# A change to a kernel

A Trainium2 kernel in raw Bass. Each change is traced through the code before it is run; then its result is given, and at the end why.

## The inputs

From the reference program:

~~~python
D_MODEL = 1024
BATCH = 1
SEQ = 256
DEPTH = 2
PLE_DIM = 256
N_EVEN = (DEPTH + 1) // 2
N_ODD = DEPTH // 2
DA_HEADS = 4
DA_HEAD_DIM = 64
DA_V_DIM = 2 * DA_HEAD_DIM
DA_QK_WIDTH = DA_HEADS * 2 * DA_HEAD_DIM
DA_WIDTH = DA_HEADS * DA_V_DIM
ROPE_THETA = 500000.0
ROT_DIM = DA_HEAD_DIM // 4
Q_BLOCK = 128
SC_WIDTH = 512
SC_WIDTH_CONV = 3
EVEN_IN_WIDTH = 3 * DA_QK_WIDTH // 2 * 2 // 2 * 0 + DA_QK_WIDTH * 2 + DA_WIDTH + 3 * SC_WIDTH
GM_WIDTH = D_MODEL
GM_GROUPS = 8
GM_GROUP_CH = GM_WIDTH // GM_GROUPS
GM_CHUNK = 128
D_FF = 2816
N_EXPERTS = 8
TOP_K = 2
MOE_BLOCK = 256
RMS_EPS = 1e-6
LN_EPS = 1e-5
HEAD_DIM = 64
D_MIX = D_MODEL
N_MIXERS = 4
N_GROUP_HEADS = D_MIX // (N_MIXERS * HEAD_DIM)
QB = 128
NEG = -1e30
TINY = 1e-30
BIG = 1e9
SWA_HEADS = N_GROUP_HEADS
SWA_KV_HEADS = 2
SWA_WINDOW = 128
MLA_HEADS = N_GROUP_HEADS
MLA_Q_RANK = 3 * D_MODEL // 16
MLA_KV_RANK = D_MODEL // 8
MLA_NOPE = 64
MLA_ROPE = 32
MLA_V = 64
ROPE_THETA_2 = 10000.0
NSA_CMP_LEN = 32
def setup_inputs(seed=0):
    out = dict(first_inputs(seed))
    for name, value in second_inputs(seed + 1).items():
        if name != "x":
            out[name + "_2"] = value
    return out
def setup_inputs(seed=0):
    import zlib
    import numpy as np
    out = dict(_drawn_inputs(seed))
    spreads = {}
    factors = {'ln_ple': 3.44,
     'c_ln_b': 4.944,
     'norm_mix_g_2': 8.0,
     'norm_mlp_g_2': 4.542,
     'b_ada_2': 2.674,
     'swa_sinks_2': 28.112,
     'mla_q_norm_g_2': 8.0,
     'mla_kv_norm_g_2': 8.0,
     'nsa_cmp_pos_k_2': 8.0,
     'nsa_cmp_pos_v_2': 31.15,
     'nsa_cmp_k_w1_2': 4.334,
     'nsa_cmp_k_w2_2': 4.198,
     'final_norm_g_2': 8.293}
    for name, (base, spread) in spreads.items():
        noise = np.random.default_rng([zlib.crc32(name.encode()), seed]).standard_normal(out[name].shape)
        drawn = base * np.exp(spread * noise) if base else spread * noise
        out[name] = jnp.asarray(drawn.astype(out[name].dtype))
    for name, factor in factors.items():
        out[name] = (out[name] * factor).astype(out[name].dtype)
    return out
~~~

## The kernel

This version passes the check below. Parts that the changes do not touch are left out, as marked.

~~~python
import math
from contextlib import ExitStack
import numpy as np
import concourse.bass as bass
from concourse import mybir
F32 = mybir.dt.float32
F32R = mybir.dt.float32r
I32 = mybir.dt.int32
U32 = mybir.dt.uint32
ALU = mybir.AluOpType
ACT = mybir.ActivationFunctionType
AX = mybir.AxisListType
P = 128
D = 1024
S = 256
KT = D // P
QB = S // P
BANK = 512
SLOT = 2048
HALF = SLOT // 2
RING = 6
# ... lines 22 to 24 left out
NE = 8
# ... lines 26 to 28 left out
NCMP = S // 16 - 1
# ... lines 30 to 42 left out
IN_BANK = (0, 1, 2, 3, 2, 3, 2)
TAIL = 8
# ... lines 45 to 57 left out
B_IN, B_V, B_SMALL, B_CMP, B_OUT, B_MLP = 0, 3, 9, 10, 12, 16
# ... lines 59 to 62 left out
def stream_order():
# ... lines 64 to 66 left out
    for n in range(SLOTS):
        if n in hosts:
            host, first, put = hosts[n], n, 0
        if host is not None:
            l, count = host
# ... lines 72 to 88 left out
def buffers_of_halves():
    moe = range(2 * W_MOE, 2 * W_PLE1)
    buffer = [(m - moe.start) % MOE_PAIRS if m in moe else m % PAIRS for m in range(2 * SLOTS)]
    held, before = {}, []
# ... lines 93 to 97 left out
def reach(done):
    m = done
    while m < 2 * SLOTS and BEFORE[m] < done:
        m += 1
    return m
# ... lines 103 to 132 left out
NORMS = ["mix0", "ffn0", "ple0", "mix1", "ffn1", "ple1", "b0mix", "b0mlp", "b1mix", "b1mlp"]
def attention_groups(block_layer):
# ... lines 135 to 142 stand in the diff
    return 2 * (u % 2) + u // 2 if kind in ("moba", "nsac", "nsas", "nsaw") else u
GROUP_BASE = [0, 4, 16]
# ... lines 145 to 148 left out
def build(nc, a, out):
    stream, consts, pos, c_in_row, lam_in, ln_rows, w_s, sinks, bada_rows, fin_row, x_in = (
        a[n] for n in ("stream", "consts", "pos", "c", "lam", "ln_rows", "w_s", "sinks", "bada_rows", "fin_row", "x"))
    with ExitStack() as ctx:
        def sb(name, shape, dt=F32):
            return ctx.enter_context(nc.sbuf_tensor(name, shape, dt))
        def sem(name):
            return ctx.enter_context(nc.semaphore(name))
        ps = ctx.enter_context(nc.psum_tensor("ps", [P, 8, BANK], F32))
# ... lines 158 to 160 left out
        x_hi = sb("x_hi", [P, KT, S], F32R)
        x_lo = sb("x_lo", [P, KT, S], F32R)
# ... lines 163 to 166 left out
        rows = sb("rows", [P, QB, D])
        ff = sb("ff", [P, 3, BANK])
        arena = sb("arena", [P, 8192])
        grow = sb("grow", [P, 2, D])
# ... lines 171 to 194 left out
        gate = sb("gate", [P, QB, NE + 1])
        most = sb("most", [P, 8])
        most_i = sb("most_i", [P, 1], I32)
# ... lines 198 to 203 stand in the diff
        ident = col("ident")
        zqk = arena[:, 0:2048].rearrange("p (t s) -> p t s", s=S)
# ... lines 206 to 238 left out
        score = nc.alloc_sbuf_tensor_at("score", [P, 2, 4, S + 1], F32, offset=score_at)
# ... lines 240 to 250 left out
        def bank(b, n=1):
            return ps[:, b:b + n, :].rearrange("p b n -> p (b n)")
# ... lines 253 to 255 left out
        half_done = sem("half_done")
# ... lines 257 to 272 left out
        first_rows = sem("first_rows")
# ... lines 274 to 288 left out
        scores_ready = sem("scores_ready")
        max_ready = sem("max_ready")
# ... lines 291 to 294 left out
        mixed_kept = sem("mixed_kept")
        heads_ready = sem("heads_ready")
        catT_ready = sem("catT_ready")
        catT_hi = sem("catT_hi")
        catT_kept = sem("catT_kept")
# ... lines 300 to 386 left out
        def _(sp):
# ... lines 388 to 404 left out
            for t in range(QB):
                sp.wait_ge(out_ready, t + 1)
                sp.dma_start(out[t * P:(t + 1) * P, :], rows[:, t, :]).then_inc(out_done, 16)
            sp.wait_ge(out_done, 16 * QB)
        @block.tensor
        def _(pe):
            def half_slot(m, shape):
                pe.wait_ge(lo_ready, m + 1)
                return [w.rearrange("p (k n) -> p k n", k=shape) for w in half_buffer(m)]
# ... lines 414 to 418 left out
            def keep_warm(n, b):
                for _ in range(n):
                    pe.matmul(ps[:, b, :], x_hi[:, 6, 0:P], x_lo[:, 4:6, :].rearrange("p a s -> p (a s)"),
                              start=True, stop=True)
            def rowsT(k):
                def turn(t, f):
                    at = ps[:, 4 + f // 2, (f % 2) * S + t * P:(f % 2) * S + (t + 1) * P]
                    c = slice(f * P, (f + 1) * P)
                    return pe.transpose(at, (resid if k == 6 or k in RAW else rows)[:, t, c], ident)
                def scaled(n):
                    if k in RAW:
                        pe.wait_ge(resid_ready, 4 * (k - 1) + 1 + n)
# ... lines 431 to 437 stand in the diff
                scaled(2)
                for f in range(KT):
# ... lines 440 to 456 left out
            def feature_tile(m, b, i):
# ... lines 458 to 462 left out
                last.then_inc(half_done, 1)
# ... lines 464 to 469 left out
            row_end = [None]
            def row_tile(m, lhs, b0, start, stop):
                w = half_slot(m, 1)
                for t in range(QB):
                    row_part(w, t, lhs, b0, start, stop)
                    if t == 1:
                        row_end[0].then_inc(half_done, 1)
            def row_part(w, t, lhs, b0, start, stop):
                for h in range(2):
                    row_end[0] = product(ps[:, b0 + 2 * t + h, :], [v[:, t * P:(t + 1) * P] for v in lhs],
                                            [v[:, 0, h * BANK:(h + 1) * BANK] for v in w], start, stop)
            def last_rows(m, lhs, b0, start):
                w = []
                for t in range(QB):
                    for n in range(len(lhs)):
# ... lines 485 to 487 left out
                        if t == 1:
                            row_end[0].then_inc(half_done, 1)
                    if t == 0:
                        row_end[0].then_inc(first_rows, 1)
            def cat_of_heads(v, k):
                return v[:, k // 2, k % 2 * S:(k % 2 + 1) * S]
            def row_product(n0, b0, branch=False, at_four=None):
                whole = KT - 3 if branch else KT
                for k in range(whole):
                    if k == 4 and at_four is not None:
                        at_four()
                    x_tile(k)
                    lhs = (x_hi[:, k, :], x_lo[:, k, :])
                    if at_four is not None and k < 4:
                        lhs = (cat_of_heads(h_hi, k), cat_of_heads(h_lo, k))
                    row_tile(2 * n0 + k, lhs, b0, k == 0, k == KT - 1)
                if branch:
                    last_rows(2 * n0 + whole, [(x_hi[:, k, :], x_lo[:, k, :]) for k in range(whole, KT)], b0, False)
            def value_rows(n0, b0=4, between=None):
                for k in range(KT):
# ... lines 508 to 514 left out
                    if k % 2:
                        last.then_inc(half_done, 1)
            def cat_transpose(tiles_):
                for t in range(QB):
                    for half in range(tiles_ // 4):
                        for i in range(4):
                            f = 4 * half + i
                            last = pe.transpose(ps[:, 4 + 2 * t + half, i * P:(i + 1) * P],
                                                rows[:, t, f * P:(f + 1) * P], ident)
                        last.then_inc(catT_ready, 1)
            def attention_parts(layer):
                groups = attention_groups(layer)
                base = GROUP_BASE[0 if layer is None else layer + 1]
# ... lines 528 to 538 stand in the diff
                        if kind == "diff":
                            r, h = 64 * (u // 2), 2 * hg + u % 2
                            q, k = zqk[r:r + 64, h, qs], zqk[r:r + 64, 4 + h, 0:kw]
                        elif kind == "swa":
                            r = 64 * (u // 2)
                            q, k = zT[r:r + 64, T_SWAQ + u % 2, qs], zT[r:r + 64, T_SWAK, 0:kw]
                        elif kind == "moba":
                            r = 64 * (u // 2)
                            q, k = zT[r:r + 64, T_MOBQ + u % 2, qs], zT[r:r + 64, T_MOBK + u % 2, 0:kw]
                        elif kind == "mla":
                            q, k = qm[:, u, qs], km[:, u, 0:kw]
                        else:
                            r = 64 * (u // 2)
# ... lines 552 to 559 stand in the diff
                    g = base + i
                    pe.wait_ge(exp_ready, g + 1)
                    pe.wait_ge(probT_kept, g)
                    nkb = 1 if kind == "nsac" else qb + 1
                    kp = NCMP if kind == "nsac" else P
                    for u in range(4):
# ... lines 566 to 572 stand in the diff
                    g = base + i
                    pe.wait_ge(probT_kept, g + 1)
                    if layer is not None:
                        if i >= 1:
                            pe.wait_ge(mixed_kept, g)
                    elif i >= 2:
                        pe.wait_ge(mixed_kept, g - 1)
                    nkb = 1 if kind == "nsac" else qb + 1
                    kp = NCMP if kind == "nsac" else P
                    vw = P if kind == "diff" else 64
                    for u in range(4):
                        o = head_of(kind, u)
                        for kb in range(nkb):
                            if kind == "diff":
                                h = 2 * hg + u % 2
                                v = v1[:, kb, h * P:(h + 1) * P]
                            elif kind == "swa":
                                v = v2[:, kb, (o // 2) * 64:(o // 2) * 64 + 64]
                            elif kind == "nsas":
                                v = v2[:, kb, 128:192]
                            elif kind == "nsaw":
                                v = v2[:, kb, 192:256]
                            elif kind == "moba":
                                v = v2[:, kb, 256 + o * 64:256 + o * 64 + 64]
                            elif kind == "mla":
                                v = vm[:, kb, o * 64:o * 64 + 64]
                            else:
                                v = vcmp[0:kp, :]
                            last = pe.matmul(ps[:, mix_bank(layer, g), o * vw:(o + 1) * vw],
                                             probT[0:kp, g % 2, u * nkb + kb, :], v,
# ... lines 603 to 619 stand in the diff
                for s, b in enumerate(banks):
                    for i in range(2):
                        feature_tile(2 * (n + s) + i, b, i)
            def down(n, j, ready, first, final):
# ... lines 624 to 662 left out
            scores, transposes, mix = attention_parts(None)
# ... lines 664 to 681 left out
            pe.wait_ge(catT_kept, 2)
            row_product(W_OUT0, 4, branch=True, at_four=lambda: pe.wait_ge(conv_ready, 1))
            rowsT(1)
            swiglu(W_FFN0)
            def ple(layer, n0):
                row_product(n0, 0)
                pe.wait_ge(ple_split, layer + 1)
# ... lines 689 to 911 left out
            for l in range(2):
# ... lines 913 to 944 left out
                def mla_queries():
# ... lines 946 to 953 left out
                    last.then_inc(half_done, 1)
# ... lines 955 to 962 left out
                def mla_values():
# ... lines 964 to 969 left out
                    last.then_inc(half_done, 1)
# ... lines 971 to 979 left out
                def compress(which, h):
# ... lines 981 to 988 left out
                    last.then_inc(half_done, 1)
# ... lines 990 to 1001 left out
                dense = [(lambda: in_tile(4, (0,)), lambda: in_tile(4, (1,))),
# ... lines 1003 to 1005 left out
                         (mla_values, lambda: compress(0, 0)),
# ... lines 1007 to 1013 stand in the diff
                for i, (first, second) in enumerate(dense):
                    first()
                    if i == 1:
                        pe.wait_ge(projT_kept, job0 + 5)
# ... lines 1018 to 1034 stand in the diff
                    return step0 + j + 1
                n = n0 + B_MLP
# ... lines 1037 to 1044 left out
        def _(dve):
# ... lines 1046 to 1051 left out
            def fold(slot):
                l, q = slot // ADA_SLOTS, PLACE["ada", slot]
                dve.wait_ge(landed[q % RING], 16 * (q // RING + 1))
                for h in range(2):
                    i = 2 * (slot % ADA_SLOTS) + h
                    src = ring[:, q % RING, h * HALF:(h + 1) * HALF]
# ... lines 1058 to 1073 left out
            def split_to(m_end):
                for m in range(split_at[0], min(m_end, split_end[0])):
                    if m % 2 == 0:
                        for slot in ada_before(m // 2):
                            fold(slot)
                    dve.wait_ge(hi_ready, m + 1)
                    a = m % 2 * HALF
                    hi, lo = half_buffer(m)
                    q = PLACE["work", m // 2]
                    dve.tensor_tensor(lo, ring[:, q % RING, a:a + HALF], hi.bitcast(F32), ALU.subtract)\
                        .then_inc(lo_ready, 1)
                    split_at[0] = m + 1
            def slots_done(n):
                split_to(reach(2 * n))
                dve.wait_ge(half_done, 2 * n)
# ... lines 1089 to 1092 left out
            def root(src, n, scale, eps):
                dve.tensor_scalar(stat[:, 0:n], src, scale, eps, ALU.mult, ALU.add).then_inc(root_asked, 1)
# ... lines 1095 to 1124 left out
            def scale(k, t):
# ... lines 1126 to 1129 left out
                else:
                    r = stat[:, 2 * t + 1:2 * t + 2] if k == 6 else stat[:, t:t + 1]
                    src, dst = (rows, resid) if k == 6 else (resid, rows)
# ... lines 1133 to 1140 left out
                    for c in [slice(0, D)] if t == 0 else [slice(0, BANK), slice(BANK, D)]:
                        dve.tensor_scalar(dst[:, t, c], src[:, t, c], r, None, ALU.mult).then_inc(rows_scaled, 1)
            def norm(k, gain, shift=None, next_half=None, before=None, between=None, early=False):
# ... lines 1144 to 1166 left out
                for f in range(KT):
                    for ahead_ in turns.get(f, ()):
                        modulate(ahead_)
                    dve.wait_ge(normed_hi, KT * NORM_AT[k] + (f + 1 if shift is not None else f // 2 * 2 + 2))
                    hi = x_hi[:, f, :].bitcast(F32)
                    if shift is not None:
# ... lines 1173 to 1176 left out
                        ins = dve.tensor_tensor(x_lo[:, f, :], xT[:, f, :], hi, ALU.subtract)
                    else:
                        ins = dve.scalar_tensor_tensor(out=x_lo[:, f, :], in0=ps[:, 4 + f // 2, (f % 2) * S:(f % 2 + 1) * S],
                                                       scalar=gain[:, f:f + 1], in1=hi, op0=ALU.mult, op1=ALU.subtract)
                    ins.then_inc(normed, 1)
# ... lines 1182 to 1188 stand in the diff
                    if t == 0:
# ... lines 1190 to 1196 stand in the diff
                    soon = gate is None or first_half
                    if t == 0:
                        dve.tensor_tensor(resid[:, t, :], resid[:, t, :], src, ALU.add).then_inc(resid_ready, 2)
                        if first_half:
                            split_to(2 * end + first_half)
                    if t == (0 if soon else 1) and k not in RAW:
                        ask_root(k, 0)
                    if t == 1:
                        for h in range(2):
                            c = slice(h * BANK, (h + 1) * BANK)
                            dve.tensor_tensor(resid[:, t, c], resid[:, t, c], src[:, c], ALU.add)\
                                .then_inc(resid_ready, 1)
                if k not in RAW:
                    scale(k, 0)
# ... lines 1211 to 1213 left out
            def attention_parts(layer):
                groups = attention_groups(layer)
                base = GROUP_BASE[0 if layer is None else layer + 1]
                def soften(i):
# ... lines 1218 to 1227 stand in the diff
                                        nsink[:, layer, :])
                    if kind in ("diff", "mla"):
                        table = col("causal", qb * S, kw)
                    else:
                        table = {"swa": col("window", qb * S, kw), "nsac": col("nsac", qb * NCMP, NCMP)}\
                            .get(kind, col("alibi", qb * S, kw))
                    for u in range(4):
                        o = head_of(kind, u)
                        slope = SLOPES[{"swa": 0, "moba": 2}.get(kind, 1) + 3 * o]
                        scale = {"mla": 96.0 ** -0.5, "diff": 0.125}.get(kind, slope)
# ... lines 1238 to 1244 stand in the diff
                    kind, qb, hg = groups[i]
                    g = base + i
# ... lines 1247 to 1251 left out
                    src = ps[:, mix_bank(layer, g), 0:4 * w].rearrange("p (u n) -> p u n", u=4)
# ... lines 1253 to 1261 left out
                    if kind.startswith("nsa"):
                        b = "csw".index(kind[3])
                        if (kind, qb) == ("nsas", 0):
                            dve.wait_ge(gates_ready, layer + 1)
# ... lines 1266 to 1276 left out
                                link(ins)
                    else:
# ... lines 1279 to 1292 stand in the diff
            hids = [0]
            def hidden(j, ready, done, paired):
# ... lines 1295 to 1306 left out
            def keep_heads(gain):
                for t in range(QB):
                    dve.wait_ge(catT_hi, t + 1)
                    hi, lo = (v[:, :, :].rearrange("p a (b s) -> p (a b) s", b=2)[:, :, t * P:(t + 1) * P]
                              for v in (h_hi, h_lo))
                    dve.scalar_tensor_tensor(out=lo, in0=ps[:, 4 + 2 * t, :].rearrange("p (f s) -> p f s", f=4),
                                             scalar=gain, in1=hi.bitcast(F32), op0=ALU.mult, op1=ALU.subtract)\
                        .then_inc(catT_kept, 1)
            def keep_gated(t):
                for half in range(2):
                    dve.wait_ge(catT_hi, 2 + 2 * t + half + 1)
                    at = slice(None), slice(4 * half, 4 * half + 4), slice(t * P, (t + 1) * P)
                    dve.tensor_tensor(x_lo[at], ps[:, 2 * t + half, :].rearrange("p (f s) -> p f s", f=4),
                                      x_hi[at].bitcast(F32), ALU.subtract).then_inc(catT_kept, 1)
            def keep_cat(count, before, gain=None):
                for n in range(count):
                    dve.wait_ge(catT_hi, before + n + 1)
                    t, h = (n, 0) if count == 2 else (n // 2, n % 2)
                    at = slice(None), slice(4 * h, 4 * h + 4), slice(t * P, (t + 1) * P)
                    src = ps[:, 4 + 2 * t + h, :].rearrange("p (f s) -> p f s", f=4)
                    hi = x_hi[at].bitcast(F32)
                    if gain is None:
                        ins = dve.tensor_tensor(x_lo[at], src, hi, ALU.subtract)
                    else:
# ... lines 1331 to 1336 stand in the diff
                dve.tensor_tensor(ada[:, c], ada_sums[:, c], col("bada", 32 * l + 16 * i, 16), ALU.add)\
                    .then_inc(ada_taken, 1)
# ... lines 1339 to 1389 left out
            def table(v):
# ... lines 1391 to 1711 left out
            for l in range(2):
# ... lines 1713 to 1773 left out
                def rope_queries():
                    dve.wait_ge(mlarot_ready, 2 * l + 2)
                    tmp = scratch[:, 0:4 * S].rearrange("p (h s) -> p h s", h=4)
                    link(dve.tensor_tensor(tmp, bank(2, 2).rearrange("p (h s) -> p h s", h=4), rep(sm, 4), ALU.mult))
# ... lines 1778 to 1784 stand in the diff
                    split_to(reach(h0 + STEP_HALVES[i][0]))
                    if i >= 1:
                        finish(i - 1)
                    soften(i + 1)
# ... lines 1789 to 1800 stand in the diff
                    hidden(j, lambda j: base + j + 1, n0 + B_MLP + mlp_up(j) + 1, False)
                if l == 1:
                    dve.wait_ge(fin_in, 32)
                add_branch(8 + 2 * l, n0 + B_ALL, grow[:, 1, :])
# ... lines 1805 to 1807 left out
        def _(act):
# ... lines 1809 to 1814 left out
            def split_to(m_end):
                for m in range(split_at[0], min(m_end, split_end[0])):
                    q, a = PLACE["work", m // 2], m % 2 * HALF
                    act.wait_ge(landed[q % RING], 16 * (q // RING + 1))
                    if BEFORE[m] >= 0:
                        act.wait_ge(half_done, BEFORE[m] + 1)
                    act.activation(half_buffer(m)[0], ring[:, q % RING, a:a + HALF], ACT.Copy).then_inc(hi_ready, 1)
                    split_at[0] = m + 1
            def slots_done(n):
                split_to(reach(2 * n))
                act.wait_ge(half_done, 2 * n)
            def square(src, junk, n):
                act.activation(junk, src, ACT.Square, accum_out=stat[:, n:n + 1]).then_inc(squared, 1)
# ... lines 1828 to 1890 left out
            def keep_tiles(dst, count, n0, first=0):
                for s in range(first, count):
                    slots_done(n0 + s + 1)
                    act.activation(dst[:, 2 * s:2 * s + 2, :].rearrange("p a s -> p (a s)"),
                                   ps[:, s % 4, :], ACT.Copy).then_inc(projT_kept, 1)
            def keep_input(n0, s):
                slots_done(n0 + IN_AT[s] + 1)
                src = ps[:, IN_BANK[s], :].rearrange("p (a s) -> p a s", a=2)
# ... lines 1899 to 1911 left out
            def attention_parts(layer):
                groups = attention_groups(layer)
                base = GROUP_BASE[0 if layer is None else layer + 1]
                def exps(i):
                    kind, qb, hg = groups[i]
                    g = base + i
# ... lines 1918 to 1924 stand in the diff
                    ins.then_inc(exp_ready, 1)
                def keep(i):
                    kind, qb, hg = groups[i]
                    g = base + i
                    nkb = 1 if kind == "nsac" else qb + 1
                    kp = NCMP if kind == "nsac" else P
                    act.wait_ge(probT_ready, g + 1)
                    if i >= 2:
                        act.wait_ge(mixed_ready, g - 1)
# ... lines 1934 to 1945 stand in the diff
                    act.activation(h_hi[:, :, :].rearrange("p a (b s) -> p (a b) s", b=2)[:, :, t * P:(t + 1) * P],
                                   ps[:, 4 + 2 * t, :].rearrange("p (f s) -> p f s", f=4),
                                   ACT.Copy, scale=gain).then_inc(catT_hi, 1)
            def keep_cat(count, before, gain=None):
                for n in range(count):
                    act.wait_ge(catT_ready, before + n + 1)
                    t, half = (n, 0) if count == 2 else (n // 2, n % 2)
# ... lines 1953 to 1958 stand in the diff
                    .then_inc(act_ready, 1)
# ... lines 1960 to 1968 left out
            act.activation(v1.rearrange("p b n -> p (b n)"), bank(0, 2), ACT.Copy).then_inc(vrows_kept, 1)
# ... lines 1970 to 1974 left out
            exps, keep = attention_parts(None)
# ... lines 1976 to 2001 left out
            def ple(layer):
                slots_done((W_PLE0, W_PLE1)[layer] + 4)
                roots_of((2, 5)[layer])
                for b in range(4):
                    act.activation(rows[:, b // 2, (b % 2) * BANK:(b % 2 + 1) * BANK], ps[:, b, :], ACT.Sigmoid,
                                   scale=stat[:, b // 2:b // 2 + 1]).then_inc(ple_gated, 1)
# ... lines 2008 to 2020 left out
            def gelu(dst, b0, t):
                for half in range(2):
                    act.activation(dst[:, t, half * BANK:(half + 1) * BANK], ps[:, b0 + 2 * t + half, :], ACT.Gelu,
                                   scale=stat[:, t:t + 1]).then_inc(gelu_done, 1)
            def keep_gated(t):
                for half in range(2):
                    act.wait_ge(catT_ready, 2 + 2 * t + half + 1)
# ... lines 2028 to 2150 left out
            for l in range(2):
# ... lines 2152 to 2161 left out
                act.activation(v2.rearrange("p b n -> p (b n)"), bank(4, 2), ACT.Copy).then_inc(vrows_kept, 1)
# ... lines 2163 to 2169 left out
                def keep_queries():
                    act.wait_ge(half_done, h0 + 2 * B_SMALL + 1)
                    act.activation(qm.rearrange("p h s -> p (h s)"), bank(2, 2), ACT.Copy).then_inc(mlaheads_kept, 1)
# ... lines 2173 to 2176 left out
                def keep_values():
                    act.wait_ge(half_done, h0 + 2 * B_SMALL + 2)
                    act.activation(vm.rearrange("p b n -> p (b n)"), bank(2), ACT.Copy).then_inc(mlaheads_kept, 1)
                def activate_blocks():
                    act.wait_ge(half_done, h0 + 2 * B_OUT)
                    act.activation(hidr[0:NCMP].rearrange("p v n -> p (v n)"), ps[0:NCMP, 7, 0:2 * P],
                                   ACT.Gelu_apprx_tanh).then_inc(cmpact_ready, 1)
                def keep_columns():
                    act.wait_ge(cmpT_ready, l + 1)
                    act.activation(hidc[:, :, 0:NCMP], ps[:, 7, 0:32].rearrange("p (v n) -> p v n", v=2)[:, :, 0:NCMP],
                                   ACT.Copy).then_inc(cmpact_ready, 1)
                def keep_blocks():
                    act.wait_ge(cmp_ready, l + 1)
                    link(act.activation(kcmp[:, 0:NCMP], ps[:, 7, 32:32 + NCMP], ACT.Copy))
                    act.activation(vcmp[0:NCMP, :], ps[0:NCMP, 7, 64:128], ACT.Copy).then_inc(cmp_kept, 1)
# ... lines 2192 to 2198 stand in the diff
                    if i in after_first:
                        after_first[i]()
                    keep(i)
                    split_to(reach(h0 + STEP_HALVES[i][1]))
                    if i < 2:
                        exps(i + 1)
                    if i in after_second:
# ... lines 2206 to 2214 stand in the diff
                    act.dma_start(ln_g, fin_row[1].partition_broadcast(P)).then_inc(fin_in, 16)
                if l == 0:
# ... lines 2217 to 2226 left out
        def _(pool):
# ... lines 2228 to 2245 left out
            pool.affine_select(out=ws, in_=ws, pattern=[[0, 8], [1, P]], compare_op=ALU.is_ge, fill=0.0,
                               base=0, channel_multiplier=-1).then_inc(ws_masked, 1)
# ... lines 2248 to 2251 left out
            pool.wait_ge(mixed_kept, GROUP_BASE[1] + 12)
# ... lines 2253 to 2261 left out
def row_slots(w):
    return [row_tiles(w[j:j + 256], 2) for j in range(0, w.shape[0], 256)]
# ... lines 2264 to 2275 left out
        both = np.concatenate([w[:, 256 * j:256 * (j + 1)] for w in (w1, w3)], 1)
        out.append([row_tiles(both[0:512], 4), row_tiles(both[512:1024], 4)])
    return out
def lay_out(i):
    f = np.float32
    slots = []
# ... lines 2282 to 2304 left out
    for l in range(2):
# ... lines 2306 to 2311 left out
        at = 0
# ... lines 2313 to 2333 left out
            small[:, 1024 + 128 * h:1024 + 128 * h + 64] = ukv[:, h, 0:64]
        small[:, 1536:1792] = ukv[:, :, 64:128].reshape(128, 256)
# ... lines 2336 to 2342 stand in the diff
                slots.append(a[j])
            if j >= 1:
                slots.append(b[j - 1])
    assert len(slots) == SLOTS, (len(slots), SLOTS)
# ... lines 2347 to 2367 left out
    for n, (kind, first) in enumerate((("swa", 0), ("nsas", 1), ("moba", 2))):
# ... lines 2369 to 2442 left out
~~~

## The check

Each version is built for the chip and then run in the instruction-level simulator with its race detector on. The run must end, and the outputs must be finite and agree with the reference within bounds. A version can fail by a data race, a semaphore race, a deadlock, NaN or inf, wrong values, a read of memory that it has not written, or a refusal by the build. The simulator fills memory that was never written with NaN and refuses most reads of bytes that still belong to an earlier tile.

## Change 1, to the kernel above

~~~diff
--- before.py
+++ after.py
@@ -135,8 +135,9 @@
     if block_layer is None:
         return [("diff", qb, hg) for hg in range(2) for qb in range(QB)]
     return [(kind, qb, 0) for kind in ("swa", "moba", "nsas", "nsaw", "mla", "nsac") for qb in range(QB)]
-def score_bank(block_layer, g, i):
-    return 0 if block_layer is None or i <= TAIL else 2 * (g % 2)
+def score_bank(block_layer, i):
+    return 0 if block_layer is None or i < TAIL else 2
+OUT_TILES = (0, 1, 6, 7, 2, 3, 4, 5)
 def mix_bank(block_layer, g):
     return 6 + g % 2 if block_layer is None else 6
 def head_of(kind, u):
@@ -198,6 +199,7 @@
         hidc = sb("hidc", [P, 2, 16])
         kcmp = sb("kcmp", [P, 16])
         vcmp = sb("vcmp", [P, 64])
+        score_c = sb("score_c", [P, QB, 4, 16])
         def col(name, a=0, n=None):
             lo, hi = COLS[name]
             return con[:, lo + a:(lo + a + n if n is not None else hi)]
@@ -431,7 +433,7 @@
                     else:
                         pe.wait_ge(rows_scaled, SCALED_AT[k] + n)
                 if k in (1, 4, 6, 7, 9):
-                    keep_warm(18, 2)
+                    keep_warm(18, 6 if k in (7, 9) else 2)
                 scaled(1)
                 for f in range(4):
                     turn(0, f)
@@ -528,11 +530,9 @@
                 def scores(i):
                     kind, qb, hg = groups[i]
                     g = base + i
-                    b = score_bank(layer, g, i)
-                    if i >= 1 and (layer is None or i <= TAIL):
+                    b = score_bank(layer, i)
+                    if i >= 1 and (layer is None or i not in (TAIL, TAIL + 2, TAIL + 3)):
                         pe.wait_ge(max_ready, 4 * g)
-                    elif i >= 2:
-                        pe.wait_ge(max_ready, 4 * (g - 1))
                     kw = NCMP if kind == "nsac" else P * (qb + 1)
                     qs = slice(qb * P, (qb + 1) * P)
                     for u in range(4):
@@ -552,8 +552,11 @@
                             q = zT[r:r + 64, T_NSAQ + u % 2, qs]
                             k = {"nsac": kcmp[r:r + 64, 0:NCMP], "nsas": zT[r:r + 64, T_KS, 0:kw],
                                  "nsaw": zT[r:r + 64, T_KW, 0:kw]}[kind]
-                        last = pe.matmul(ps[:, b + u // 2, (u % 2) * S:(u % 2) * S + kw], q, k,
-                                         start=True, stop=True)
+                        at = ps[:, b + u // 2, (u % 2) * S:(u % 2) * S + kw]
+                        if kind == "nsac":
+                            c = S * qb + (u % 2) * P
+                            at = ps[:, (7, 5)[u // 2], c:c + kw]
+                        last = pe.matmul(at, q, k, start=True, stop=True)
                     last.then_inc(scores_ready, 1)
                 def transposes(i):
                     kind, qb, hg = groups[i]
@@ -566,7 +569,8 @@
                         for kb in range(nkb):
                             n = u * nkb + kb
                             last = pe.transpose(ps[0:kp, 4 + n // 4, (n % 4) * P:(n % 4 + 1) * P],
-                                                score[:, g % 2, u, kb * P:kb * P + kp], ident)
+                                                (score_c[:, qb] if kind == "nsac" else score[:, g % 2])
+                                                [:, u, kb * P:kb * P + kp], ident)
                     last.then_inc(probT_ready, 1)
                 def mix(i):
                     kind, qb, hg = groups[i]
@@ -603,17 +607,6 @@
                                              start=kb == 0, stop=kb == nkb - 1)
                     last.then_inc(mixed_ready, 1)
                 return scores, transposes, mix
-            def attention_rest(parts, first, count, warm=0):
-                scores, transposes, mix = parts
-                for i in range(first, count):
-                    if i + 2 < count:
-                        scores(i + 2)
-                    keep_warm(warm, 7)
-                    transposes(i)
-                    if i > first:
-                        mix(i - 1)
-                    keep_warm(warm, 7)
-                mix(count - 1)
             def up(n, banks, j, ready):
                 if j >= 2:
                     pe.wait_ge(hid_ready, ready(j - 2))
@@ -1007,7 +1000,24 @@
                          (mla_rotations, lambda: compress(0, 1)),
                          (lambda: compress(1, 0), lambda: compress(1, 1)),
                          (compressed_columns, compressed_heads)]
-                parts = scores, transposes, mix = attention_parts(l)
+                o0 = 2 * (n0 + B_OUT)
+                def out_lhs(n):
+                    return x_hi[:, OUT_TILES[n], :], x_lo[:, OUT_TILES[n], :]
+                def first_heads():
+                    pe.wait_ge(max_ready, 4 * (GROUP_BASE[1 + l] + TAIL))
+                    for t in range(QB):
+                        for i in range(4):
+                            f = OUT_TILES[i]
+                            last = pe.transpose(ps[:, t, i * P:(i + 1) * P], rows[:, t, f * P:(f + 1) * P], ident)
+                        last.then_inc(catT_ready, 1)
+                def two_heads(f0, b):
+                    for t in range(QB):
+                        for i in range(2):
+                            f = f0 + i
+                            last = pe.transpose(ps[:, b, (2 * t + i) * P:(2 * t + i + 1) * P],
+                                                rows[:, t, f * P:(f + 1) * P], ident)
+                    last.then_inc(catT_ready, 1)
+                scores, transposes, mix = attention_parts(l)
                 pe.wait_ge(projT_kept, job0 + 3)
                 scores(0)
                 pe.wait_ge(vrows_kept, 2 + l)
@@ -1018,17 +1028,51 @@
                     if i + 1 == TAIL:
                         pe.wait_ge(mla_ready, l + 1)
                     scores(i + 1)
+                    if i + 1 == TAIL:
+                        first_heads()
                     transposes(i)
                     second()
                     mix(i)
                 scores(TAIL + 1)
+                transposes(TAIL)
                 pe.wait_ge(cmp_kept, l + 1)
-                attention_rest(parts, TAIL, 12, 5)
-                pe.wait_ge(mixed_kept, GROUP_BASE[1 + l] + 12)
+                scores(TAIL + 2)
+                scores(TAIL + 3)
+                pe.wait_ge(catT_kept, 6 + 4 * l + 2)
+                w = [half_slot(o0 + n, 1) for n in range(3)]
+                for n in range(3):
+                    row_part(w[n], 0, out_lhs(n), 0, n == 0, False)
+                mix(TAIL)
+                pe.wait_ge(max_ready, 4 * (GROUP_BASE[1 + l] + TAIL + 2))
+                for n in range(3):
+                    row_part(w[n], 1, out_lhs(n), 0, n == 0, False)
+                    row_end[0].then_inc(half_done, 1)
+                pe.wait_ge(max_ready, 4 * (GROUP_BASE[1 + l] + TAIL + 4))
+                transposes(TAIL + 1)
+                mix(TAIL + 1)
+                transposes(TAIL + 2)
+                row_tile(o0 + 3, out_lhs(3), 0, False, False)
+                pe.wait_ge(mixed_kept, GROUP_BASE[1 + l] + TAIL + 2)
+                two_heads(2, 5)
+                mix(TAIL + 2)
+                transposes(TAIL + 3)
+                pe.wait_ge(catT_kept, 6 + 4 * l + 3)
+                row_tile(o0 + 4, out_lhs(4), 0, False, False)
+                mix(TAIL + 3)
                 pe.wait_ge(heads_ready, 2 + l)
-                cat_transpose(8)
-                pe.wait_ge(catT_kept, 10 + 4 * l)
-                row_product(n0 + B_OUT, 4, branch=True)
+                two_heads(4, 4)
+                w = []
+                for t in range(QB):
+                    for n in range(5, KT):
+                        if t == 0:
+                            w.append(half_slot(o0 + n, 1))
+                        if (t, n) == (0, 6):
+                            pe.wait_ge(catT_kept, 6 + 4 * l + 4)
+                        row_part(w[n - 5], t, out_lhs(n), 0, False, n == KT - 1)
+                        if t == 1:
+                            row_end[0].then_inc(half_done, 1)
+                    if t == 0:
+                        row_end[0].then_inc(first_rows, 1)
                 rowsT(7 + 2 * l)
                 step0 = J1 + l * J2
                 def ready(j):
@@ -1182,7 +1226,7 @@
             def gain(k):
                 return col("gain", 8 * k, 8)
             branches = [0]
-            def add_branch(k, end, gate=None, first_half=0):
+            def add_branch(k, end, gate=None, first_half=0, b0=4):
                 split_to(2 * end)
                 branches[0] += 1
                 for t in range(QB):
@@ -1190,7 +1234,7 @@
                         dve.wait_ge(first_rows, branches[0])
                     else:
                         dve.wait_ge(half_done, 2 * end)
-                    src = bank(4 + 2 * t, 2)
+                    src = bank(b0 + 2 * t, 2)
                     if gate is not None:
                         link(dve.tensor_tensor(rows[:, t, :], src, gate, ALU.mult))
                         src = rows[:, t, :]
@@ -1218,10 +1262,12 @@
                     kind, qb, hg = groups[i]
                     g = base + i
                     kw = NCMP if kind == "nsac" else P * (qb + 1)
-                    src = bank(score_bank(layer, g, i), 2).rearrange("p (u k) -> p u k", u=4)[:, :, 0:kw]
+                    src = bank(score_bank(layer, i), 2).rearrange("p (u k) -> p u k", u=4)[:, :, 0:kw]
                     sc = score[:, g % 2, :, 0:kw]
+                    if kind == "nsac":
+                        sc = score_c[:, qb, :, 0:kw]
                     dve.wait_ge(scores_ready, g + 1)
-                    if i >= 2:
+                    if i >= 2 and kind != "nsac":
                         dve.wait_ge(probT_ready, g - 1)
                     if kind == "swa":
                         dve.tensor_copy(score[:, g % 2, :, kw:kw + 1].rearrange("p u o -> p (u o)"),
@@ -1238,7 +1284,11 @@
                         start = -GUARD
                         if kind == "swa":
                             start = nsink[:, layer, o:o + 1]
-                        dve.tensor_tensor_reduce(out=sc[:, u, :], in0=src[:, u, :], in1=table, scale=-scale,
+                        src_u = src[:, u, :]
+                        if kind == "nsac":
+                            c = S * qb + (u % 2) * P
+                            src_u = ps[:, (7, 5)[u // 2], c:c + kw]
+                        dve.tensor_tensor_reduce(out=sc[:, u, :], in0=src_u, in1=table, scale=-scale,
                                                  scalar=start, op0=ALU.add, op1=ALU.min,
                                                  accum_out=soft[:, g % 4, 0, u:u + 1]).then_inc(max_ready, 1)
                 def finish(i):
@@ -1279,14 +1329,6 @@
                         dve.wait_ge(mixed_ready, g + 1)
                         link_kept(dve.tensor_tensor(dst, src, bc(rden, 64), ALU.mult), g)
                 return soften, finish
-            def attention_rest(parts, first, count):
-                soften, finish = parts
-                for i in range(first, count):
-                    if i + 2 < count:
-                        soften(i + 2)
-                    if i > first:
-                        finish(i - 1)
-                finish(count - 1)
             def link_kept(ins, g):
                 ins.then_inc(mixed_kept, 1)
                 dve.wait_ge(mixed_kept, g + 1)
@@ -1331,6 +1373,18 @@
                         ins = dve.scalar_tensor_tensor(out=x_lo[at], in0=src, scalar=gain, in1=hi,
                                                        op0=ALU.mult, op1=ALU.subtract)
                     ins.then_inc(catT_kept, 1)
+            def first_heads(before):
+                for t in range(QB):
+                    dve.wait_ge(catT_hi, before + t + 1)
+                    hi, lo = (v.rearrange("p (a b) s -> p a b s", b=2)[:, 0:4:3, :, t * P:(t + 1) * P]
+                              for v in (x_hi, x_lo))
+                    dve.tensor_tensor(lo, ps[:, t, :].rearrange("p (a b s) -> p a b s", a=2, b=2), hi.bitcast(F32),
+                                      ALU.subtract).then_inc(catT_kept, 1)
+            def two_heads(f0, b, before):
+                dve.wait_ge(catT_hi, before + 1)
+                hi, lo = (v[:, f0:f0 + 2, :].rearrange("p f (t s) -> p t f s", t=2) for v in (x_hi, x_lo))
+                dve.tensor_tensor(lo, ps[:, b, :].rearrange("p (t f s) -> p t f s", t=2, f=2), hi.bitcast(F32),
+                                  ALU.subtract).then_inc(catT_kept, 1)
             def take_columns(l, i):
                 dve.wait_ge(folded, 2 * ADA_SLOTS * l + COLUMNS)
                 c = slice(16 * i, 16 * i + 16)
@@ -1778,7 +1832,7 @@
                     link(dve.tensor_tensor(qm, qm, rep(cm, 4), ALU.mult))
                     dve.tensor_tensor(qm, qm, tmp, ALU.add).then_inc(mla_ready, 1)
                 extra = {0: scale_latents, 1: split_latents, 3: blocks_of_keys, 4: rope_key, 5: rope_queries}
-                parts = soften, finish = attention_parts(l)
+                soften, finish = attention_parts(l)
                 split_to(reach(h0 + 12))
                 soften(0)
                 for i in range(TAIL):
@@ -1789,12 +1843,24 @@
                     if i in extra:
                         extra[i]()
                     split_to(reach(h0 + STEP_HALVES[i][1]))
+                o0, cat0 = 2 * (n0 + B_OUT), 6 + 4 * l
+                first_heads(cat0)
                 finish(TAIL - 1)
                 soften(TAIL + 1)
-                attention_rest(parts, TAIL, 12)
-                keep_cat(4, 6 + 4 * l)
+                soften(TAIL + 2)
+                soften(TAIL + 3)
+                finish(TAIL)
+                split_to(reach(o0 + 1))
+                finish(TAIL + 1)
+                split_to(reach(o0 + 3))
+                two_heads(2, 5, cat0 + 2)
+                finish(TAIL + 2)
+                split_to(reach(o0 + 4))
+                finish(TAIL + 3)
+                split_to(reach(o0 + 5))
+                two_heads(4, 4, cat0 + 3)
                 dve.wait_ge(gates_kept, 4 * (l + 1))
-                add_branch(7 + 2 * l, n0 + B_OUT + 4, grow[:, 0, :], first_half=1)
+                add_branch(7 + 2 * l, n0 + B_OUT + 4, grow[:, 0, :], first_half=1, b0=0)
                 norm(7 + 2 * l, modg[:, 1, :], ada[:, 16:24], next_half=2 * (n0 + B_MLP) + 2)
                 base = J1 + l * J2
                 for j in range(J2):
@@ -1918,7 +1984,7 @@
                     kw = NCMP if kind == "nsac" else P * (qb + 1) + (kind == "swa")
                     for u in range(4):
                         o = head_of(kind, u)
-                        sc = score[:, g % 2, u, 0:kw]
+                        sc = (score_c[:, qb] if kind == "nsac" else score[:, g % 2])[:, u, 0:kw]
                         act.wait_ge(max_ready, 4 * g + u + 1)
                         ins = act.activation(sc, sc, ACT.Exp, bias=soft[:, g % 4, 0, u:u + 1], scale=-1.0,
                                              accum_out=soft[:, g % 4, 1, o:o + 1])
@@ -1934,12 +2000,6 @@
                     act.activation(probT[0:kp, g % 2, 0:4 * nkb, :].rearrange("p a b -> p (a b)"),
                                    bank(4, 2)[0:kp, 0:4 * nkb * P], ACT.Copy).then_inc(probT_kept, 1)
                 return exps, keep
-            def attention_rest(parts, first, count):
-                exps, keep = parts
-                for i in range(first, count):
-                    keep(i)
-                    if i + 2 < count:
-                        exps(i + 2)
             def keep_heads(gain):
                 for t in range(QB):
                     act.wait_ge(catT_ready, t + 1)
@@ -1953,6 +2013,16 @@
                     act.activation(x_hi[:, 4 * half:4 * half + 4, t * P:(t + 1) * P],
                                    ps[:, 4 + 2 * t + half, :].rearrange("p (f s) -> p f s", f=4),
                                    ACT.Copy, scale=1.0 if gain is None else gain).then_inc(catT_hi, 1)
+            def first_heads(before):
+                for t in range(QB):
+                    act.wait_ge(catT_ready, before + t + 1)
+                    act.activation(x_hi.rearrange("p (a b) s -> p a b s", b=2)[:, 0:4:3, :, t * P:(t + 1) * P],
+                                   ps[:, t, :].rearrange("p (a b s) -> p a b s", a=2, b=2), ACT.Copy)\
+                        .then_inc(catT_hi, 1)
+            def two_heads(f0, b, before):
+                act.wait_ge(catT_ready, before + 1)
+                act.activation(x_hi[:, f0:f0 + 2, :].rearrange("p f (t s) -> p t f s", t=2),
+                               ps[:, b, :].rearrange("p (t f s) -> p t f s", t=2, f=2), ACT.Copy).then_inc(catT_hi, 1)
             def activations(j, done, func, paired):
                 slots_done(done)
                 act.activation(acth[:, j % 2, :], ps[:, (2 if paired else 1) * (j % 2), :], func)\
@@ -2192,7 +2262,7 @@
                 after_first = {3: keep_queries, 4: keep_values, 7: keep_columns}
                 after_second = {0: lambda: keep_input(n0, 4), 1: lambda: keep_input(n0, 5),
                                 2: lambda: keep_input(n0, 6), 3: keep_keys, 6: activate_blocks, 7: keep_blocks}
-                parts = exps, keep = attention_parts(l)
+                exps, keep = attention_parts(l)
                 exps(0)
                 for i in range(TAIL):
                     split_to(reach(h0 + STEP_HALVES[i][0]))
@@ -2206,9 +2276,21 @@
                         after_second[i]()
                     if i >= 2:
                         exps(i + 1)
+                o0, cat0 = 2 * (n0 + B_OUT), 6 + 4 * l
+                first_heads(cat0)
                 exps(TAIL + 1)
-                attention_rest(parts, TAIL, 12)
-                keep_cat(4, 6 + 4 * l)
+                keep(TAIL)
+                exps(TAIL + 2)
+                exps(TAIL + 3)
+                split_to(reach(o0 + 1))
+                keep(TAIL + 1)
+                split_to(reach(o0 + 2))
+                keep(TAIL + 2)
+                split_to(reach(o0 + 3))
+                two_heads(2, 5, cat0 + 2)
+                keep(TAIL + 3)
+                split_to(reach(o0 + 5))
+                two_heads(4, 4, cat0 + 3)
                 split_to(2 * (n0 + B_MLP) + 1)
                 norm_hi(7 + 2 * l, 2 * (n0 + B_MLP) + PAIRS)
                 if l == 1:
@@ -2336,7 +2418,8 @@
         slots.append(small)
         for n in ("nsa_cmp_k_w1_2", "nsa_cmp_v_w1_2"):
             slots.append(row_tiles(np.asarray(i[n])[l], 16))
-        slots += row_slots(np.asarray(i["w_out_2"])[l])
+        by_heads = row_slots(np.asarray(i["w_out_2"])[l])
+        slots += [by_heads[n // 2] for n in OUT_TILES[::2]]
         a, b = tile_slots(np.asarray(i["w_up_2"])[l]), row_slots(np.asarray(i["w_down_2"])[l])
         for j in range(J2 + 1):
             if j < J2:
~~~

### Trace

1. Hunks in order.
- `score_bank`: bank 0 for i<8, bank 2 for i≥8; new `OUT_TILES`.
- New `score_c` [P,2,4,16] fp32, 512 bytes per partition.
- `rowsT`: `keep_warm` moves to bank 6 for k=7,9.
- PE `scores`: the `max_ready` wait is dropped for i=8,10,11; nsac scores go to banks 7 and 5.
- PE `transposes` and ACT `exps` use `score_c` for nsac.
- `attention_rest` removed on three engines.
- PE tail: `first_heads` (banks 0,1), `two_heads` (banks 5,4), output product in banks 0-3.
- DVE: `add_branch` takes `b0`; `soften` reads banks 7/5 for nsac and drops its `probT_ready` wait; new `first_heads`, `two_heads`, tail.
- ACT: new `first_heads`, `two_heads`, tail.
- Host: `w_out_2` slots reordered.

2. Numbers for l=0: base 4. Groups are swa 0,1; moba 2,3; nsas 4,5; nsaw 6,7; mla 8,9; nsac 10,11. So g=12..15 for i=8..11. mla i=8 has nkb=1 (transposes in bank 4); i=9 has nkb=2 (banks 4,5); nsac has nkb=1.

3. `catT` counts. The old wait was `catT_kept ≥ 10+4l`. The new code gives 2+1+1=4 increments from cat0=6, and PE waits for 8, 9, 10. The totals agree. Each of the three semaphores keeps one incrementing engine in this stretch. The host order `OUT_TILES[::2]` = 0,6,2,4 gives slots 0,3,1,2, which is tiles 0,1,6,7,2,3,4,5 and matches `out_lhs`.

4. `scores(8)` into banks 2,3 with no `max_ready` wait: who last used them? `keep_values` reads bank 2 on ACT at i=4, and PE later passes `probT_kept` waits raised by later ACT instructions. `rope_queries` reads banks 2,3, and `pe.wait_ge(mla_ready, l + 1)` precedes `scores(8)`. Ordered. `scores(9)` waits `max_ready ≥ 4*13`, the end of `soften(8)`.

5. PE `first_heads` into banks 0,1. It waits `max_ready ≥ 4*(4+8)=48`, the end of `soften(7)`, the last reader of banks 0,1. It reads `rows` tiles 0,1,6,7. `mix(6)` waited `mixed_kept ≥ 10`, so `finish(0..5)` are complete, which covers swa and moba. The `dst` columns are left out. ACT then overwrites `x_hi` tiles 0,1,6,7, while the old `keep_warm` reading `x_hi[:, 6]` is gone from this stretch. The `in_tile` readers stand early in `dense`, before the `catT_ready` increments in matmul order.

6. ACT against DVE in banks 0,1: DVE waits `catT_hi ≥ 7` before reading bank 0, while ACT reads bank 1. Different banks, so no clash. PE's `row_part` writes to banks 0,1 follow `catT_kept ≥ 8`; writes to banks 2,3 follow `max_ready ≥ 56`, the end of `soften(9)`. Both closed by those waits.

7. Bank 7 under `scores(10)`. `keep_blocks` reads bank 7, links the first copy, and the second raises `cmp_kept`; PE waits `cmp_kept ≥ l+1` first. Closed.

8. Bank 5 under `scores(10)`. Its last writer is `transposes(7)` (nkb=2), and `mix(7)` waits `probT_kept ≥ 12`, so `keep(7)` is done. `keep(8)` reads `bank(4, 2)[0:128, 0:512]`, which is bank 4 only. Free to write.

9. Are `scores(11)` and `soften(10)` kept apart? PE issues `scores(TAIL + 2)` then `scores(TAIL + 3)`. With `i not in (TAIL, TAIL + 2, TAIL + 3)`, neither waits on `max_ready`.
- `scores(10)`, qb=0: u=0,1 write bank 7 columns 0:15 and 128:143; u=2,3 write the same columns of bank 5. The last matmul raises `scores_ready` to 15.
- `scores(11)`, qb=1: columns 256:271 and 384:399 of banks 7 and 5. All 128 partitions are written. `scores_ready` becomes 16.
- `soften(10)` on DVE waits only `scores_ready ≥ g+1 = 15`, then reads bank 7 columns 0:15 and 128:143, then bank 5.

What precedes it on DVE? `soften(9)` waits `scores_ready ≥ 14` and `probT_ready ≥ 12` (`transposes(7)`). `first_heads` waits `catT_hi ≥ 8`, and `finish(7)` waits for `mix(7)`. All of these rest on PE work earlier than `scores(10)`. No DVE wait before `soften(10)` implies 16. In the other direction, PE meets `max_ready ≥ 60` only through the wait for 64, after `scores(11)`.

So the four matmuls of `scores(11)` and the four reads of `soften(10)` are unordered. The bytes are disjoint, but bank and quadrants are the same. The Trainium skill, "PSUM — Partial Sum Buffer", states that a TensorE write and a VectorE read on one bank and quadrant collide even on disjoint columns, and that guarding must go by bank. The missing order is certain; whether the two overlap in time depends on the schedule.

10. Is the overlap in time plausible? PE reaches `scores(10)` after `transposes(8)` and `cmp_kept`. `transposes(8)` needs `exps(8)`, issued at the end of ACT's loop after `keep_blocks`. `soften(9)` needs only `scores(9)`, one PE step earlier, but DVE first has `first_heads` and `finish(7)`. DVE may be idle at the wait for 15 or arrive late. Either way the semaphores give no edge, so this is a PSUM bank conflict in banks 7 and 5.

11. Bank 5 later. `transposes(9)` follows `max_ready ≥ 64`, the end of `soften(11)`. `two_heads(2, 5)` follows `mix(9)`, which waits for `keep(9)` (`probT_kept ≥ 14`); `keep(10)` reads bank 4 only. `mixed_kept ≥ 14` covers the mla results.

12. Bank 4 for `two_heads(4, 4)`: `mix(11)` waited `probT_kept ≥ 16`. The `heads_ready` wait stays where the `mixed_kept` wait is dropped; its incrementer is left out, though the pool waits `mixed_kept ≥ 16`.

13. `score_c` is written by `soften` in columns 0:15; `exps` waits `max_ready` per u, and `transposes` reads 0:15 after `exp_ready`. Written before read. `soft[:, g % 4]`: `soften(11)` writes slot 3, row 0, after `finish(7)` in DVE order; `exps(7)` was done before `mix(7)`. `exps(11)` writes row 1 after `max_ready ≥ 61`.

14. Cycle search. PE's `catT_kept ≥ 8` needs ACT `first_heads`, which follows the loop and needs only earlier PE work. ACT's `reach(o0+1)` waits `half_done ≥ o0+1`, raised after `max_ready ≥ 56`, which does not need `keep(9)`. ACT's `reach(o0+5)` needs `row_tile(o0+4)`, which needs DVE `two_heads(2,5)`, behind ACT's own earlier `two_heads`. The first three `half_slot` calls need `lo_ready ≥ o0+3` from the loop; `STEP_HALVES` and `PAIRS` are left out. No cycle shows in the printed lines.

15. Accumulation: banks 0-3 each get `start` once (n=0) and no other PE write until the stop. `keep_warm` in bank 6 avoids the banks `add_branch` now reads, and precedes the `rowsT` transposes into bank 6 in PE order.

16. Weighing. Values, counts and the other bank handovers close. The one open fault is step 9: `scores(11)` writes banks 7 and 5 while `soften(10)` may read them, with no semaphore between. It is first met in layer 0's tail. If the detector compares only bytes or actual times, the version could pass; by the bank rule the forecast is a PSUM bank conflict.

Verdict before the run: it fails with a data race (chance of passing: 42 in 100).

### Result

The version failed with a data race.

~~~text
PsumBankConflict: PSUM bank conflict (core 0): DVE READ(ps) and the earlier PE WRITE(ps) both use PSUM bank 7, partitions 0-31, and nothing orders them: the earlier instruction is PE instruction #7039 and engine DVE is only synchronized with PE instructions through #7037.
Prior Instruction I-11408 :  PE Matmult out=[dt.float32@ps_set+3968:[[4096, 128], [1, 15]]] in=[dt.float32@kcmp_set:[[16, 64], [1, 15]], dt.float32@arena_set+1920:[[8192, 64], [1, 128]]] start_tensor_calc=True stop_tensor_calc=True tile_size=(64, 128) tile_position=(0, 0) 
Current Instruction I-18817 : DVE TENSOR_TENSOR_REDUCE_ADD_MIN wait:S[scores_ready]>=15 out=[dt.float32@score_c_set:[[128, 128], [1, 15]], dt.float32@soft_set+32:[[64, 128], [1, 1]]] in=[dt.float32@ps_set+3584:[[4096, 128], [1, 15]], dt.float32@con_set+316:[[4576, 128], [1, 15]], 100000000000000000000, -0.39685025811195374] isa_opcode=174 verify=True op_name=TENSOR_TENSOR_REDUCE_ADD_MIN rd1_en=True subdim=0 shape=CustomDveShape.TTSS imm2=0.0 row=2 perf_max=0 stateful=False 
~~~

## Trying a fix

Step 9 found it. The message's PE write, +3968 in bank 7 (3584 + 384), is `scores(11)`, u=1; the DVE read at 3584 is `soften(10)`, u=0, waiting for 15. The read must wait for 16, which leaves both PE score steps back to back.

~~~diff
--- before.py
+++ after.py
@@ -1267,5 +1267,5 @@
                     if kind == "nsac":
                         sc = score_c[:, qb, :, 0:kw]
-                    dve.wait_ge(scores_ready, g + 1)
+                    dve.wait_ge(scores_ready, base + 12 if kind == "nsac" else g + 1)
                     if i >= 2 and kind != "nsac":
                         dve.wait_ge(probT_ready, g - 1)
~~~

Both nsac softens wait until `scores(11)` is complete, in each layer, so banks 7 and 5 have no later score write beside the reads. `scores(11)` needs nothing from `soften(10)`, hence no cycle, and no count changes. The remaining risk is a later fault that the first stop hid: the bank handovers of `two_heads`, `keep_warm` in bank 6, or the left-out split tables. Chance of passing: 77 in 100.

The patched version passed the check.

The pass confirms that the wait for `base + 12` closes the conflict in both layers and that no fault hid behind it; the patched version was not run on a chip. It cures the fault and gives up only the overlap of `soften(10)` with `scores(11)`. "The read must wait for 16" is too strong: a PE wait for `max_ready ≥ 60` before `scores(11)` would also order the two, but would part the score steps.

## Why change 1 failed

The rule that decides the case is in the Trainium skill, "PSUM — Partial Sum Buffer": two engines on one bank and quadrant collide even at different addresses. Before the change, groups after `TAIL` alternated banks by `2 * (g % 2)` and waited for `max_ready ≥ 4 * (g - 1)`. On a chip (not run), an overlap in time would raise the collision error and can return wrong reads.

The trace in hindsight. The forecast was right, by the right cause; step 9 decided it. The result settles the doubts of steps 10 and 16: for two engines in PSUM the detector compares by bank and quadrant and by order, not by bytes or actual overlap, so the 42 was too high. Steps 5, 12 and 14 rested on left-out lines (`dst` columns, the `heads_ready` incrementer, `STEP_HALVES`, `PAIRS`); the patched version's pass shows no further fault there in the simulator.

To carry over. When a change packs two groups' matmul outputs into different columns of one PSUM bank and drops the wait between them, check each pair of a read of one group and a matmul of the other on the same bank and quadrant: either the read waits for that matmul, or the matmul waits for the read. The increment of the reader's own group orders neither when the other group's matmul is issued after it.
